# A change to a kernel

A Trainium2 kernel in raw Bass. Each change is traced through the code before it is run; then its result is given, and at the end why.

## The inputs

From the reference program:

~~~python
D_MODEL = 1024
BATCH = 1
SEQ = 1024
DEPTH = 1
D_MIX = D_MODEL
N_BRANCH = 3
LRU_HEADS = 4
LRU_BLOCK = D_MIX // LRU_HEADS
LRU_CONV_WIDTH = 4
LRU_C = 8.0
HGRN_HEADS = 8
HGRN_DK = D_MIX // HGRN_HEADS
HGRN_DV = D_MIX // HGRN_HEADS
HGRN_CHUNK = 64
GATE_CLIP = 30.0
CONF_WIDTH = 31
MEM_LEN = 256
XA_HEADS = 4
XA_HEAD_DIM = D_MODEL // XA_HEADS
D_FF = 4 * D_MODEL
EPS = 1e-6
IN_SPLIT_SIZES = (D_MIX, D_MIX,
                  D_MIX, D_MIX, D_MIX, D_MIX,
                  D_MIX, D_MIX,
                  N_BRANCH * D_MODEL)
N_IN = sum(IN_SPLIT_SIZES)
kernel_name = "hybrid_rglru_hgrn2_conformer_block"
~~~

The reference program's inputs, by name, type and shape:

~~~text
x: float32 [1, 1024, 1024]
mem: float32 [1, 256, 1024]
hgrn_lower_bounds: float32 [1, 1024]
norm_pre_mix: float32 [1, 1024]
norm_post_mix: float32 [1, 1024]
w_in: float32 [1, 1024, 11264]
lru_conv_w: float32 [1, 4, 1024]
lru_conv_b: float32 [1, 1024]
lru_wx: float32 [1, 4, 256, 256]
lru_bx: float32 [1, 1024]
lru_wa: float32 [1, 4, 256, 256]
lru_ba: float32 [1, 1024]
lru_lambda: float32 [1, 1024]
hgrn_norm_g: float32 [1, 128]
conf_dw_w: float32 [1, 31, 1024]
conf_dw_b: float32 [1, 1024]
conf_ln_g: float32 [1, 1024]
conf_ln_b: float32 [1, 1024]
w_branch: float32 [1, 3, 1024, 1024]
w_mix_out: float32 [1, 1024, 1024]
norm_pre_xa: float32 [1, 1024]
norm_post_xa: float32 [1, 1024]
mem_norm_g: float32 [1, 1024]
xa_wq: float32 [1, 1024, 1024]
xa_wkv: float32 [1, 1024, 2048]
xa_wo: float32 [1, 1024, 1024]
norm_pre_mlp: float32 [1, 1024]
norm_post_mlp: float32 [1, 1024]
mlp_w1: float32 [1, 1024, 4096]
mlp_w2: float32 [1, 4096, 1024]
~~~

## The kernel

This version passes the check below. Parts that the changes do not touch are left out, as marked.

~~~python
from contextlib import ExitStack
import concourse.bass as bass
from concourse import mybir
F32 = mybir.dt.float32
F32R = mybir.dt.float32r
U8 = mybir.dt.uint8
ACT = mybir.ActivationFunctionType
ALU = mybir.AluOpType
AX_X = mybir.AxisListType.X
P = 128
D = 1024
T = 1024
M = 256
KB = D // P
HALF = T // 2
# ... lines 16 to 21 stand in the diff
CLIP = 30.0
LRU_C = 8.0
DK_SCALE = float(P) ** -0.5
XA_HEADS = 4
XA_SCALE = float(D // XA_HEADS) ** -0.5
MT = M // P
# ... lines 28 to 30 left out
LRU_W = 16
CONF_W = LRU_W + LW
# ... lines 33 to 56 left out
class Steps:
    def __init__(self, eng, sem):
        self.eng, self.sem, self.base, self.k = eng, sem, 0, 0
    def at(self, ins):
        ins.then_inc(self.sem, 1)
        self.k += 1
        return self.base + self.k
    def wait(self, value):
        self.eng.wait_ge(self.sem, value)
    def loop(self, per, start=0):
        self.per, self.start, self.before = per, start, self.base + self.k
    def body(self, i):
        self.base, self.k = self.before + (i - self.start) * self.per, 0
    def end(self, n):
# ... lines 71 to 76 left out
def first(i):
    return type(i) is int and i == 0
def build(nc, xT, memT, wall, lru_gates, params, masks, ident_in, out):
    with ExitStack() as ctx:
        def sem(name):
            return ctx.enter_context(nc.semaphore(name))
        def sems(name, n=2):
            return [sem(f"{name}{i}") for i in range(n)]
        origin = -(-nc.sbuf_base // 64) * 64
        def at(name, offset, shape, dt=F32):
            return nc.alloc_sbuf_tensor_at(name, shape, dt, offset=origin + offset)
        ROW = T * 4
# ... lines 89 to 95 stand in the diff
        WGT = 1472 + 4 * KB * NP + 512 + 64
        w_raw = at("w_raw", WGT, [P, 2, KB, P])
        w_hi = at("w_hi", WGT + 2 * ROW, [P, 2, KB, P], F32R)
        w_lo = at("w_lo", WGT + 4 * ROW, [P, 2, KB, P], F32R)
        w_kv = at("w_kv", WGT + 2 * ROW, [P, 4, KB, P])
        KV_SLOT = (0, 2, 1, 3)
        M0 = N_CONF // 2
        HT = WGT + 6 * ROW
# ... lines 104 to 106 left out
        CONV = HT + 16 * ROW
        PAD = CW - 1
        UB = (T + PAD + 2) * 4
        ub = [at(f"ub{p}", CONV + p * UB, [P, T + PAD]) for p in range(2)]
# ... lines 111 to 116 stand in the diff
        kv_sb = [at(f"kv{i}", CONV + 2 * i * ROW, s, F32R) for i, s in
                 enumerate(([P, KB, M], [P, KB, M], [P, MT, D], [P, MT, D]))]
        macc = [at(f"macc{h}", CONV + h * 4 * ROW, [P, KB, HALF]) for h in range(2)]
        gst = [at(f"gst{i}", ARENA + (18 + i) * ROW, [P, 2, HALF]) for i in range(2)]
        cdev = at("cdev", HT + 8 * ROW, [P, KB, T])
# ... lines 122 to 128 stand in the diff
        k_t = at("k_t", ARENA + 12 * ROW, [P, 2, M])
        m_rt = at("m_rt", ARENA + 12 * ROW + 2 * M * 4, [P, MT])
        m_id = at("m_id", ARENA + 13 * ROW, [P, MT, P])
        mem_sq = at("mem_sq", ARENA + 14 * ROW, [P, KB, M])
        x_acc = at("x_acc", ARENA + 16 * ROW, [P, T])
        x_r = at("x_r", ARENA + 17 * ROW, [P, T])
        m_acc = at("m_acc", ARENA + 18 * ROW, [P, M])
        m_r = at("m_r", ARENA + 18 * ROW + 1024, [P, M])
# ... lines 137 to 147 left out
        lg_lo = at("lg_lo", L + 8 * ROW, [P, 2, 2, 2 * P], F32R)
        lgx = at("lgx", L + 9 * ROW, [P, 2, T])
        lga = at("lga", L + 11 * ROW, [P, 2, T])
        lsq = at("lsq", L + 13 * ROW, [P, 2, T])
# ... lines 152 to 163 stand in the diff
        hg["oc"] = at("hg_oc", CONV + 2 * UB + ROW, [P, T])
        hg["rt"] = at("hg_rt", CONV + 2 * UB + 2 * ROW, [P, T])
        yb_hi = [at(f"yb_hi{s}", ARENA + s * 8 * ROW, [P, KB, HALF], F32R) for s in range(2)]
        yb_lo = [at(f"yb_lo{s}", ARENA + s * 8 * ROW + 4 * ROW, [P, KB, HALF], F32R) for s in range(2)]
        yst = [at(f"yst{i}", ARENA + (16 + i) * ROW, [P, 2, HALF]) for i in range(2)]
        nt = [at(f"nt{i}", ARENA + (17 - i) * ROW, [P, 2, HALF]) for i in range(2)]
        xs_mix = at("xs_mix", ARENA + 8 * ROW, [P, 4, 2, HALF])
# ... lines 171 to 183 left out
        ps = [ctx.enter_context(nc.psum_tensor(f"ps{u}", [P, T], F32)) for u in range(2)]
        xa = ctx.enter_context(nc.psum_tensor("xa", [P, T], F32))
        xb = ctx.enter_context(nc.psum_tensor("xb", [P, T], F32))
# ... lines 187 to 211 left out
        def one(d, t):
            return d[bass.ds(t, 1)].rearrange("t p n -> p (t n)")
        par_in, ident_loaded, mask_in, mem_in = sem("par_in"), sem("ident_loaded"), sem("mask_in"), sems("mem_in")
# ... lines 215 to 221 left out
        evac = sems("evac")
# ... lines 223 to 230 left out
        conv_done, conv_stored, glu_stored, glu_loaded = sem("conv_done"), sem("conv_stored"), sem("glu_stored"), sems("glu_loaded")
# ... lines 232 to 235 left out
        hsig, hsigq, hsigg, diag_done, lv_ready, lv_done, lv_free = (
            sem(s) for s in ("hsig", "hsigq", "hsigg", "diag_done", "lv_ready", "lv_done", "lv_free"))
        vtr_done, vtok_done, kr_ready, ktr_done, krt_done, ds_done, state_ready = (
            sem(s) for s in ("vtr_done", "vtok_done", "kr_ready", "ktr_done", "krt_done", "ds_done", "state_ready"))
        out_done, osq_done, oc_done, hstat_done, hrt_done, hy_ready, hy_stored, hy_free = (
            sem(s) for s in ("out_done", "osq_done", "oc_done", "hstat_done", "hrt_done", "hy_ready", "hy_stored", "hy_free"))
# ... lines 242 to 254 left out
        q_hi_done, kv_loaded = sem("q_hi_done"), sem("kv_loaded")
        sc_done, nmax_ready, exp_done, p_ready, tr_done, pt_hi_done, pt_split, pv_done, o_hi_done, o_split = (
            sem(s) for s in ("sc_done", "nmax_ready", "exp_done", "p_ready", "tr_done", "pt_hi_done", "pt_split",
# ... lines 258 to 263 stand in the diff
            def mm3(out, wh, wl, xh, xl, start, stop):
                nc.tensor.matmul(out, wh, xh, start=start, stop=False)
                nc.tensor.matmul(out, wh, xl, start=False, stop=False)
# ... lines 267 to 270 left out
            def product(u, out, hi, lo, cols=slice(None)):
                for k in range(KB):
                    mm = mm3(out, w_hi[:, u, k], w_lo[:, u, k], hi[:, k, cols], lo[:, k, cols], k == 0, k == KB - 1)
                return mm
# ... lines 275 to 281 left out
            def half_pair(m, r, hi, lo, between=None):
                for u in range(2):
# ... lines 284 to 287 left out
                    product(u, half_bank(u, r), hi, lo).then_inc(mm_done, 1)
# ... lines 289 to 292 left out
            def keys_tile(n):
                slot = KV_SLOT[n % 4]
                pe.wait_ge(kvw_loaded[slot], 16 * (n // 4 + 1))
                if n >= 4:
                    pe.wait_ge(evac[n % 2], n // 2 - 1)
                for k in range(KB):
                    if n == 0 and k % 4 == 0:
                        pe.wait_ge(mem_scaled, k // 4 + 1)
                    mm = nc.tensor.matmul(key_bank(n), w_kv[:, slot, k], mem_g[:, k], start=k == 0, stop=k == KB - 1)
                mm.then_inc(mm_done, 1)
            def values_tile(n):
                slot, group, pair = KV_SLOT[n % 4], (n - KB) // 4, n % 4
                pe.wait_ge(kvw_loaded[slot], 16 * (n // 4 + 1))
                for mt in range(MT):
                    if n == KB:
                        pe.wait_ge(evac[mt], KB // 2)
                    for k in range(2):
                        mm = nc.tensor.matmul(ps[mt][:, group * HALF:(group + 1) * HALF],
# ... lines 311 to 313 left out
                mm.then_inc(mm_done, 1)
            keys_tile(0)
            pe.wait_ge(mem_acc_done, 1)
            nc.tensor.matmul(xa[:, 0:M], ones[:], m_acc[:], start=True, stop=True).then_inc(mem_stat, 1)
# ... lines 318 to 320 left out
            for n in range(2):
                cols = slice(n * HALF, (n + 1) * HALF)
                mm = nc.tensor.matmul(xb[:, cols], ones[:], x_acc[:, cols], start=True, stop=True)
            mm.then_inc(x_stat, 1)
# ... lines 325 to 330 left out
            with pe.Fori(0, KB // 2) as b:
# ... lines 332 to 338 left out
                for p in range(2):
                    for g, acc in enumerate((xa, xb)):
                        if p:
                            pe.wait_ge(lgate_done, 4 * b + g + 1)
                        for n in range(2):
                            cols = slice(n * HALF, (n + 1) * HALF)
                            for k in range(2):
                                w = slice(p * P, (p + 1) * P)
                                mm = mm3(acc[:, cols], lg_hi[:, g, k, w], lg_lo[:, g, k, w],
# ... lines 348 to 353 stand in the diff
                return mm
# ... lines 355 to 385 stand in the diff
                    cols = slice(n * HALF, (n + 1) * HALF)
                    mm = nc.tensor.matmul(xa[:, cols], ones[:], hg["osq"][:, cols], start=True, stop=True)
                mm.then_inc(hstat_done, 1)
            def tiles_beside_tail(m, h):
                take(m, 0)
                half_of(0, 0)
                level(h - 1, LEVELS)
# ... lines 393 to 400 left out
            for h in runs(pe, KB):
# ... lines 402 to 410 left out
                if not first(h):
                    pe.wait_ge(oc_done, h)
                per_chunk(NCH, lambda c, ch: nc.tensor.matmul(
                    xb[:, ch], hg["k"][:, ch], hg["q"][:, ch], start=True, stop=True)).then_inc(diag_done, 1)
# ... lines 415 to 427 left out
                per_chunk(NCH, lambda c, ch: nc.tensor.transpose(xa[:, ch], hg["vt"][:, ch], ident[:])).then_inc(vtr_done, 1)
# ... lines 429 to 432 left out
            def all_tokens_sum(acc, ready, count, done):
                pe.wait_ge(ready, count)
                for n in range(2):
                    cols = slice(n * HALF, (n + 1) * HALF)
                    mm = nc.tensor.matmul(xa[:, cols], ones[:], acc[:, cols], start=True, stop=True)
# ... lines 438 to 472 left out
            def scores(h, hd):
                for st in range(ST):
# ... lines 475 to 477 left out
                    bank = xb[:, (c % 2) * HALF:(c % 2) * HALF + M]
                    rows = slice(st * P, (st + 1) * P)
                    for k in range(2):
                        t = 2 * hd + k
                        mm = mm3(bank, yb_hi[h][:, t, rows], yb_lo[h][:, t, rows], kh[:, t], kl[:, t], k == 0, k == 1)
                    mm.then_inc(sc_done, 1)
            def probs_turn(h, hd):
                i = h * XA_HEADS + hd
                pe.wait_ge(p_ready, ST * (i + 1))
                for mt in range(MT):
                    for st in range(ST):
                        at0 = mt * HALF + st * P
                        mm = nc.tensor.transpose(xa[:, at0:at0 + P], prob[i % 2][:, st, mt * P:(mt + 1) * P], ident[:])
                mm.then_inc(tr_done, 1)
            def values(h, hd):
# ... lines 493 to 499 left out
                for dt in range(2):
                    t = 2 * hd + dt
                    for mt in range(MT):
                        w = slice(t * P, (t + 1) * P)
                        mm = mm3(spare[dt], vh[:, mt, w], vl[:, mt, w], pt_hi[:, mt], pt_lo[:, mt], mt == 0, mt == MT - 1)
# ... lines 505 to 535 left out
        def _(dve):
            v = nc.vector
            s = Steps(dve, dve_step)
            def done(ins):
                s.wait(s.at(ins))
# ... lines 541 to 547 left out
            def add(out, a, b):
                return v.tensor_tensor(out, a, b, ALU.add)
            def mul(out, a, b):
                return v.tensor_tensor(out, a, b, ALU.mult)
# ... lines 552 to 563 left out
            for i in range(2):
                dve.wait_ge(mem_in[i], 16)
                rows = slice(4 * i, 4 * i + 4)
                v.tensor_tensor(mem_g[:, rows], mem[:, rows],
                                der[:, NEG + NEG_GAINS.index(G_MEM), rows].rearrange("p (k o) -> p k o", o=1).to_broadcast([P, 4, M]),
                                ALU.mult).then_inc(mem_scaled, 1)
            dve.wait_ge(mem_sq_done, 2)
            v.tensor_reduce(m_acc[:], mem_sq[:].rearrange("p k m -> p m k"), AX_X, ALU.add).then_inc(mem_acc_done, 1)
            dve.wait_ge(mem_rt, 1)
            done(newton(m_r[:], m_acc[:], xa[:, 0:M], 1.0 / D))
            def token_scales():
                dve.wait_ge(ident_loaded, 16)
                for mt in range(MT):
                    done(mul(m_id[:, mt], m_r[:, mt * P:(mt + 1) * P], ident[:]))
                v.tensor_reduce(m_rt[:], m_id[:], AX_X, ALU.add).then_inc(mem_normed, 1)
                for gain in NEG_GAINS[1:]:
                    done(negated(gain))
# ... lines 581 to 588 stand in the diff
                done(sub(LB, TM, TM))
                affine(LB1, LB, -1.0, 1.0)
                done(v.tensor_scalar(TZ, TW, 2.0, None, ALU.add))
                done(v.reciprocal(TZ, TZ))
                done(mul(TZ, TW, TZ))
                done(mul(TZ2, TZ, TZ))
                done(v.tensor_scalar(TP, TZ2, 1.0 / 15.0, None, ALU.mult))
# ... lines 596 to 601 left out
            def keys_scaled(n):
# ... lines 603 to 606 left out
                mul(k_t[:, n % 2], key_bank(n), m_r[:]).then_inc(k_scaled, 1)
# ... lines 608 to 610 left out
            def square_sums(k):
                dve.wait_ge(xsq_done, k + 1)
                if k == 0:
                    ins = v.tensor_copy(x_acc[:], xsq[:, 0])
                else:
                    dve.wait_ge(xacc_done, k)
                    ins = add(x_acc[:], x_acc[:], xsq[:, k % 2])
                ins.then_inc(xacc_done, 1)
# ... lines 619 to 649 left out
            def conv_taps(src, c, taps, base):
                for j in taps:
                    w = pc(c, CONF_W + j)
                    acc = cacc[j % 2][:]
                    if j == CW - 1:
                        s.wait(base + j - 1)
                        ins = v.scalar_tensor_tensor(cout[:], src[:, j:j + T], w, acc, ALU.mult, ALU.add)
                    elif j >= 2:
                        s.wait(base + j - 1)
                        ins = v.scalar_tensor_tensor(acc, src[:, j:j + T], w, acc, ALU.mult, ALU.add)
                    elif j == 0:
                        ins = affine(acc, src[:, 0:T], w, pc(c, CONF_B))
                    else:
                        ins = v.tensor_scalar(acc, src[:, j:j + T], w, None, ALU.mult)
# ... lines 664 to 684 left out
            for i in runs(dve, KB // 2 - 1):
# ... lines 686 to 695 left out
                last = conv_taps(ub[0], 2 * i, range(16, CW), base)
# ... lines 697 to 704 left out
            with dve.Fori(0, KB // 2) as b:
# ... lines 706 to 710 left out
                for p in range(2):
# ... lines 712 to 714 left out
                    for j in range(1, LW):
                        ins = v.scalar_tensor_tensor(lxc[:, p], lxb[p][:, j:j + T], pc(c, LRU_W + j), lxc[:, p], ALU.mult, ALU.add)
                        if j < LW - 1:
                            done(ins)
                    ins.then_inc(xc_ready, 1)
# ... lines 720 to 723 left out
                for p in range(2):
                    dve.wait_ge(lgate_done, 4 * b + 2 * p + 2)
                    ca = der[:, 2, bass.ds(2 * b + p, 1)]
                    v.tensor_scalar(lga[:, p], lga[:, p], ca, -1e-6, ALU.mult, ALU.min).then_inc(la_ready, 1)
                    gated.append(s.at(mul(lgx[:, p], lgx[:, p], lxc[:, p])))
                for p in range(2):
                    dve.wait_ge(ldec_done, 2 * b + p + 1)
                    v.scalar_tensor_tensor(ltanh[:, p], lsq[:, p], 1.0, ltanh[:, p], ALU.add, ALU.mult).then_inc(lm_ready, 1)
                for p in range(2):
                    dve.wait_ge(lmult_done, 2 * b + p + 1)
                    s.wait(gated[p])
                    done(mul(lgx[:, p], lgx[:, p], lsq[:, p]))
                    s.wait(s.at(v.tensor_tensor_scan(lga[:, p], ldec[:, p], lgx[:, p], 0.0, ALU.mult, ALU.add)))
# ... lines 737 to 773 stand in the diff
                if first(h):
                    w = pc(c, CONF_W + i)
                    if i == 0:
                        dve.wait_ge(glu_loaded[0], 16)
                        s.at(affine(late[0][:], ub[1][:, 0:T], w, pc(c, CONF_B)))
                    else:
                        s.at(v.tensor_scalar(late[1][:], ub[1][:, 1:1 + T], w, None, ALU.mult))
                    return
                if i < 2:
                    s.wait(s.base)
                else:
                    s.wait(late_step[i - 2])
                acc = late[i % 2][:]
                j = 4 * h - 2 + i
                late_step[i] = s.at(v.scalar_tensor_tensor(acc, ub[1][:, bass.ds(j, T)], par[:, c, bass.ds(CONF_W + j, 1)], acc,
                                                           ALU.mult, ALU.add))
            late_step = {}
            def states(h):
                dve.wait_ge(ylru_stored, 16 * KB // 2)
                dve.wait_ge(ds_done, h)
# ... lines 794 to 801 stand in the diff
            def gated_output(h, m):
                dve.wait_ge(evac[1], m)
                dve.wait_ge(oc_done, h)
                return s.at(v.scalar_tensor_tensor(gg[:], gg[:], -1.0, hg["oc"][:], ALU.mult, ALU.mult))
            def normed_output(h, gated):
                dve.wait_ge(hrt_done, h)
                done(newton(hg["rt"][:], hg["nw"][:], xa[:], 1.0 / P))
                s.wait(gated)
                mul(gg[:], gg[:], hg["rt"][:]).then_inc(hy_ready, 1)
            def head(h):
                m = N_HG // 2 + 2 * h
                if not first(h):
                    scores_out(h - 1, LEVELS)
# ... lines 815 to 825 stand in the diff
                lb, lb1 = (der[:, i, bass.ds(h, 1)] for i in (0, 1))
                dve.wait_ge(hsig, 2 * h + 2)
# ... lines 828 to 840 stand in the diff
                dve.wait_ge(ylru_stored, 16 * KB // 2)
                queries(h, 2, last)
                if not first(h):
                    normed_output(h, gated)
                dve.wait_ge(diag_done, h + 1)
                v.tensor_tensor(hg["attn"][:].rearrange("p (n c) -> p n c", c=CHUNK), xb[:].rearrange("p (n c) -> p n c", c=CHUNK),
                                ident[:].rearrange("p (o c) -> p o c", o=1).to_broadcast([P, NCH, CHUNK]), ALU.mult).then_inc(lv_free, 1)
                dve.wait_ge(lv_free, (LEVELS + 1) * h + 1)
# ... lines 849 to 855 stand in the diff
                dve.wait_ge(hy_free, h + 1)
                v.scalar_tensor_tensor(gg[:], ps[1][:], pc(h, HG_G), sp_[:], ALU.mult, ALU.mult).then_inc(evac[1], 1)
                s.wait(widen(h, LEVELS))
                mul(hg["kr"][:], k[:], b[:]).then_inc(kr_ready, 1)
                scores_out(h, LEVELS - 1)
# ... lines 861 to 867 stand in the diff
            s.end(KB)
            scores_out(KB - 1, LEVELS)
            states(KB)
            last = s.base + s.k
            s.wait(last)
            c = KB - 2
            last = s.at(v.scalar_tensor_tensor(late[0][:], ub[1][:, CW - 1:CW - 1 + T], pc(c, CONF_W + CW - 1), late[0][:],
                                               ALU.mult, ALU.add))
# ... lines 876 to 878 left out
            def centred(p):
# ... lines 880 to 884 left out
                for u in range(2):
                    mul(yst[p % 2][:, u], cdev[:, 2 * j + u, cols], crs[:, cols]).then_inc(y_pre, 1)
# ... lines 887 to 892 left out
            for i in range(KB // 2):
                dve.wait_ge(glu_loaded[1 - i % 2], 16 * ((i + 1) // 2) + 16)
                cout_free(i + KB // 2, True)
                last = conv_taps(ub[i % 2], 2 * i + 1, range(CW), s.base + s.k)
# ... lines 897 to 917 left out
            for q in range(24):
# ... lines 919 to 921 left out
                slot = gst[q % 2]
# ... lines 923 to 967 left out
            def residual(c, j):
                h = c % 2
                pair = xx[h][:, 2 * j:2 * j + 2]
                if c < 4:
# ... lines 972 to 974 left out
                    both = rn[h][:].rearrange("p (o n) -> p o n", o=1).to_broadcast([P, 2, HALF])
                    last = s.at(mul(pair, pair, both))
                else:
                    for u in range(2):
                        t = 2 * j + u
                        last = s.at(scaled(xx[h][:, t], xx[h][:, t], par[:, t, G_POST_MLP:G_POST_MLP + 1], rn[h][:]))
# ... lines 981 to 983 left out
            def pre_low(c, j):
                h, gain = c % 2, (G_PRE_XA, G_PRE_MLP)[c // 2]
                hi, lo = ((hx_hi, hx_lo), (yb_hi, yb_lo))[c // 2]
                for u in range(2):
                    t = 2 * j + u
                    dve.wait_ge(hn_hi_done, KB * c + t + 1)
                    ins = v.scalar_tensor_tensor(lo[h][:, t], xx[h][:, t], par[:, t, gain:gain + 1], hi[h][:, t].bitcast(F32),
# ... lines 991 to 1114 left out
            for h in range(2):
                m0 = (N_MLP + h * 2 * FFB * KB) // 2
                for kind, b in MLP_ORDER:
# ... lines 1118 to 1131 left out
                    elif b:
                        wait_sum(m0)
                        for j in range(KB // 2):
# ... lines 1135 to 1138 left out
                            else:
                                done(add(sums[h], sums[h], sqm[:, 0]))
                                ins = add(sums[h] if j < 3 else nacc[h][:], sums[h], sqm[:, 1])
# ... lines 1142 to 1148 left out
        def _(act):
            a = nc.scalar
            s = Steps(act, act_step)
            def done(ins):
                s.wait(s.at(ins))
            def copy(out, x, scale=1.0):
                return a.activation(out, x, ACT.Copy, scale=scale)
# ... lines 1156 to 1197 left out
            def gelu(m, p):
                act.wait_ge(mm_done, 2 * m + p + 3)
                a.activation(lgel[:, p], ps[p][:], ACT.Gelu_apprx_tanh).then_inc(evac[p], 1)
            s.loop(2)
            for b in runs(act, KB // 2):
                s.body(b)
                m = N_LRU // 2 + 2 * b
                for p in range(2):
                    act.wait_ge(mm_done, 2 * m + p + 1)
                    copy(lxb[p][:, LW - 1:], ps[p][:]).then_inc(evac[p], 1)
                if not first(b):
                    act.wait_ge(ylru_ready, 2 * b)
                for p in range(2):
                    act.wait_ge(xc_ready, 2 * b + p + 1)
                    copy(lxc_hi[:, p], lxc[:, p]).then_inc(xc_hi_done, 1)
# ... lines 1213 to 1219 left out
                for p in range(2):
# ... lines 1221 to 1223 left out
                    a.activation(lsq[:, p], ldec[:, p], ACT.Square).then_inc(ldec_done, 1)
# ... lines 1225 to 1228 left out
            s.end(KB // 2)
            def state_keys(h):
                act.wait_ge(ktr_done, h)
                last = (NCH - 1) * CHUNK
                copy(hg["krt"][:, 0:last], xa[:, 0:last]).then_inc(krt_done, 1)
# ... lines 1234 to 1241 stand in the diff
            def head(h):
                m = N_HG // 2 + 2 * h
                if not first(h):
                    state_keys(h)
                act.wait_ge(evac[0], m + 1)
                for out_, sign in ((hg["sp"], 1.0), (hg["sn"], -1.0)):
                    a.activation(out_[:], hg["zc"][:], ACT.Sigmoid, scale=sign).then_inc(hsig, 1)
                if not first(h):
                    output(h)
                act.wait_ge(mm_done, 2 * m + 2)
                a.activation(hg["qs"][:], ps[1][:], ACT.Sigmoid).then_inc(hsigq, 1)
# ... lines 1253 to 1259 stand in the diff
                act.wait_ge(vtr_done, h + 1)
                copy(hg["vtok"][:], xa[:]).then_inc(vtok_done, 1)
            act.wait_ge(glu_stored, 16 * (KB // 2 + 1))
            head(0)
            s.loop(1, start=1)
# ... lines 1265 to 1269 left out
            def branch_high(p):
                idx, j = divmod(p, 4)
                y = yst[p % 2]
                if BR_ORDER[idx][0] == 2:
                    for u in range(2):
                        act.wait_ge(y_pre, KB * BR_ORDER[idx][1] + 2 * j + u + 1)
                        c = 2 * j + u
                        last = s.at(a.activation(y[:, u], y[:, u], ACT.Silu, bias=pc(c, CONF_LB), scale=pc(c, CONF_G)))
                    s.wait(last)
                else:
                    act.wait_ge(y_loaded[p % 2], 16 * (p // 2 + 1))
                copy(yb_hi[idx % 2][:, 2 * j:2 * j + 2], y[:]).then_inc(y_hi_done, 1)
            for i in range(4):
                for r in range(3):
                    for u, buf in enumerate((sigb, gbuf)):
# ... lines 1285 to 1290 left out
                        a.activation(buf[:], ps[u][:], ACT.Sigmoid).then_inc(evac[u], 1)
# ... lines 1292 to 1404 left out
            def exponentials(i):
                if i >= 2:
                    act.wait_ge(tr_done, i - 1)
                for st in range(ST):
                    c = ST * i + st
                    bank = xb[:, (c % 2) * HALF:(c % 2) * HALF + M]
# ... lines 1411 to 1476 left out
        def _(pool):
            nc.gpsimd.memset(small[:, 12:13], 0.0).then_inc(w_high, 1)
            pool.wait_ge(w_high, 1)
            for i in runs(pool, (N_END - N_CONF) // 2):
                m = M0 + i
                for u in range(2):
                    pool.wait_ge(w_loaded[u], 16 * i + 16)
                    pool.wait_ge(mm_done, 2 * m + u - 1 if not first(i) else 2 * m + 2 * u - 2)
                    nc.gpsimd.tensor_tensor(small[:, 13:14], small[:, 12:13], small[:, 12:13], ALU.add)
                    nc.gpsimd.tensor_scalar(w_hi[:, u], w_raw[:, u], 1.0, 1.0, ALU.mult, ALU.mult).then_inc(w_high, 1)
# ... lines 1487 to 1489 left out
        def _(sp):
            def weights(m, u, shift=0):
                if type(m) is not int or m > M0:
                    sp.wait_ge(w_split, 2 * (m - M0) + u - 1)
                sp.dma_start(w_raw[:, u], wall[bass.ds(2 * m + u - shift, 1)].rearrange("o p n -> p (o n)")).then_inc(w_loaded[u], 16)
# ... lines 1495 to 1500 left out
            def kv_weights(n):
                slot = KV_SLOT[n % 4]
                if n >= 4:
                    sp.wait_ge(mm_done, n - 3)
                sp.dma_start(w_kv[:, slot], wall[n:n + 1].rearrange("o p n -> p (o n)")).then_inc(kvw_loaded[slot], 16)
# ... lines 1506 to 1511 left out
            kv_weights(1)
            sp.dma_start(ident[:], ident_in).then_inc(ident_loaded, 16)
            for n in range(2, 4):
# ... lines 1515 to 1521 stand in the diff
                sp.wait_ge(evac[1], N_CONF // 2 + 2 * i)
                sp.dma_start(one(glu_d, i - 1), ub[1][:, PAD:]).then_inc(glu_stored, 16)
                sp.wait_ge(conv_done, i)
                sp.dma_start(one(conv_d, 2 * i - 2), cout[:]).then_inc(conv_stored, 16)
# ... lines 1526 to 1536 left out
            def lru_store(b):
                sp.wait_ge(ylru_ready, 2 * b)
                sp.dma_start(lru_d[bass.ds(2 * b - 2, 2)].rearrange("t p n -> p t n"), lgel[:]).then_inc(ylru_stored, 16)
            for b in runs(sp, KB // 2):
# ... lines 1541 to 1543 left out
                if first(b):
                    sp.wait_ge(evac[1], N_LRU // 2)
                    sp.dma_start(one(glu_d, KB // 2 - 1), ub[1][:, PAD:]).then_inc(glu_stored, 16)
                    sp.wait_ge(glu_stored, 16 * KB // 2)
                    sp.dma_start(one(glu_d, KB // 2), ub[0][:, PAD:]).then_inc(glu_stored, 16)
                else:
                    sp.wait_ge(lg_split, b)
                sp.dma_start(lg_raw[:].rearrange("p g k n -> p (g k n)"), one(lru_gates, b)).then_inc(lg_loaded, 16)
                if not first(b):
                    lru_store(b)
            def hgrn_store(h):
                sp.wait_ge(hy_ready, h)
                sp.dma_start(one(hgrn_d, h - 1), hg["gg"][:]).then_inc(hy_stored, 16)
                sp.wait_ge(hy_stored, 16 * h)
            sp.sem_inc(hy_free, 1)
            for h in runs(sp, KB):
                m = N_HG // 2 + 2 * h
                for q in range(4):
# ... lines 1562 to 1567 stand in the diff
                    hgrn_store(h)
                    sp.sem_inc(hy_free, 1)
            def gate_store(m):
                for u, buf in enumerate((sigb, gbuf)):
                    sp.wait_ge(evac[u], m)
                    sp.dma_start(one(gate_d, 2 * m - 2 + u - N_GATE), buf[:]).then_inc(gate_stored[u], 16)
# ... lines 1574 to 1578 left out
            def odd_conv_store(i):
                sp.wait_ge(conv_done, KB // 2 + i)
                sp.dma_start(one(conv_d, 2 * i - 1), cout[:]).then_inc(conv_stored, 16)
            def load_glu(i):
                sp.dma_start(ub[i % 2][:, PAD:], one(glu_d, i)).then_inc(glu_loaded[1 - i % 2], 16)
            sp.wait_ge(evac[1], N_GATE // 2 - 1)
            load_glu(0)
            for g in range(12):
# ... lines 1587 to 1595 left out
                if g == 2:
                    sp.wait_ge(conv_done, KB // 2)
                    sp.dma_start(one(conv_d, KB - 2), cout[:]).then_inc(conv_stored, 16)
# ... lines 1599 to 1646 left out
def kernel(x, mem, hgrn_lower_bounds, norm_pre_mix, norm_post_mix, w_in, lru_conv_w, lru_conv_b, lru_wx, lru_bx,
# ... lines 1648 to 1677 left out
    params = np.empty((P, KB, NP), f32)
    for j, v in ((G_PRE_MIX, norm_pre_mix), (G_POST_MIX, norm_post_mix), (G_PRE_XA, norm_pre_xa),
                 (G_POST_XA, norm_post_xa), (G_PRE_MLP, norm_pre_mlp), (G_POST_MLP, norm_post_mlp),
                 (G_MEM, mem_norm_g), (HLB, hgrn_lower_bounds), (LRU_B, lru_conv_b), (LRU_BX, lru_bx),
                 (LRU_BA, lru_ba), (LRU_LAM, lru_lambda), (CONF_B, conf_dw_b), (CONF_G, conf_ln_g),
                 (CONF_LB, conf_ln_b)):
        params[:, :, j] = np.asarray(v)[0].reshape(KB, P).T
    params[:, :, HG_G] = np.asarray(hgrn_norm_g)[0][:, None]
# ... lines 1686 to 1692 stand in the diff
    nc = bacc.Bacc("TRN2", target_bir_lowering=False, num_devices=1)
    handles = {k: nc.dram_tensor(k, list(a.shape), F32, kind="ExternalInput").ap()
               for k, a in arrays.items()}
    out = nc.dram_tensor("out", [D, T], F32, kind="ExternalOutput").ap()
    build(nc, *handles.values(), out)
    res = run_bass_kernel_spmd(nc, [arrays], core_ids=[0])
    return np.ascontiguousarray(res.results[0]["out"].T)[None]
~~~

## The check

Each version is built for the chip and then run in the instruction-level simulator with its race detector on. The run must end, and the outputs must be finite and agree with the reference within bounds. A version can fail by a data race, a semaphore race, a deadlock, NaN or inf, wrong values, a read of memory that it has not written, or a refusal by the build. The simulator fills memory that was never written with NaN and refuses most reads of bytes that still belong to an earlier tile.

## Change 1, to the kernel above

~~~diff
--- before.py
+++ after.py
@@ -16,6 +16,7 @@
 CHUNK = 128
 NCH = T // CHUNK
 LEVELS = 7
+TIME_ORDER = (0, 1, 2, 3, 7, 6, 5, 4)
 CW, LW = 31, 4
 FFB = 4
 EPS = 1e-6
@@ -89,7 +90,6 @@
         HROW = HALF * 4
         ident = at("ident", 0, [P, P])
         ones = at("ones", 512, [P, P])
-        lvmask = at("lvmask", 1024, [P, LEVELS, CHUNK // 2], U8)
         par = at("par", 1472, [P, KB, NP])
         der = at("der", 1472 + 4 * KB * NP, [P, 16, KB])
         small = at("small", 1472 + 4 * KB * NP + 512, [P, 16])
@@ -111,6 +111,8 @@
         sigb = at("sigb", CONV + 2 * UB, [P, T])
         cout = at("cout", CONV + 2 * UB + 3 * ROW, [P, T])
         gbuf = at("gbuf", CONV + 2 * UB + 4 * ROW, [P, T])
+        lvmask = at("lvmask", CONV + 2 * UB + 3 * ROW, [P, LEVELS, HALF], U8)
+        lvmask_in = at("lvmask_in", CONV + 2 * UB + 3 * ROW, [P, LEVELS * HALF // 4])
         cmu = at("cmu", CONV + 2 * UB + 5 * ROW, [P, T])
         crs = at("crs", CONV + 2 * UB + 6 * ROW, [P, T])
         ARENA = CONV + 2 * UB + 7 * ROW
@@ -122,7 +124,6 @@
         assert 5 * ROW <= 2 * UB + 3 * ROW
         xx = [at(f"xx{h}", CONV + h * 4 * ROW, [P, KB, HALF]) for h in range(2)]
         sqm = at("sqm", ARENA - ROW, [P, 2, HALF])
-        mask_f = at("mask_f", ARENA + 19 * ROW, [P, LEVELS, CHUNK // 2])
         x_sb = at("x_sb", ARENA, [P, KB, T])
         mem = at("mem", ARENA + 8 * ROW, [P, KB, M])
         mem_g = at("mem_g", ARENA + 10 * ROW, [P, KB, M])
@@ -152,12 +153,13 @@
         lgel = at("lgel", L + 15 * ROW, [P, 2, T])
         TOP = L + 17 * ROW
         assert origin + TOP <= nc.sbuf_usable_end, (origin + TOP, nc.sbuf_usable_end)
-        names = ("zc", "sp", "sn", "f", "b", "k", "q", "qp2", "kp0", "kp1", "vt", "vtok", "gg", "attn",
+        names = ("zc", "sp", "sn", "f", "b", "k", "q", "qp2", "kp", "kp2", "vt", "vtok", "gg", "attn",
                  "kr", "krt", "qpf", "state", "osq")
         hg = {}
         for i, name in enumerate(names):
             hg[name] = at(f"hg_{name}", ARENA + i * ROW, [P, T])
         hqp = [at(f"hg_qp{i}", ARENA + (7, 19)[i // 2] * ROW + i % 2 * HROW, [P, HALF]) for i in range(4)]
+        hkp = [at(f"hg_kp{i}", ARENA + (8 + i // 2) * ROW + i % 2 * HROW, [P, HALF]) for i in range(3)]
         hg["qs"] = at("hg_qs", CONV, [P, T])
         hg["nw"] = at("hg_nw", CONV + 2 * UB + 6 * ROW, [P, T])
         assert ROW <= UB
@@ -258,6 +260,11 @@
                              "pv_done", "o_hi_done", "o_split"))
         ffsq_done, ff_hi_done, ff_split, ysq_done = (sem(s) for s in ("ffsq_done", "ff_hi_done", "ff_split", "ysq_done"))
         out_stored = sem("out_stored")
+        def pairs(x, at0, step, n, skip, c, one=1):
+            x = x[:]
+            return bass.AP(x.tensor, x.offset + at0, [x.ap[0], [step, 2], [skip, n], [one, c]])
+        def turned(x, n):
+            return x[:, 0:HALF] if n == 0 else x[:, HALF:T][:, ::-1]
         block = ctx.enter_context(nc.Block())
         @block.tensor
         def _(pe):
@@ -348,6 +355,11 @@
                                          lxc_hi[:, k, cols], lxc_lo[:, k, cols], k == 0, k == 1)
                         mm.then_inc(lmm_done, 1)
                 half_of(1, 1).then_inc(mm_done, 1)
+            def in_order(n, product):
+                for i in range(n):
+                    c = TIME_ORDER[i]
+                    mm = product(slice(i * CHUNK, (i + 1) * CHUNK), slice(c * CHUNK, (c + 1) * CHUNK))
+                return mm
             def per_chunk(n, product):
                 for c in range(n):
                     mm = product(c, slice(c * CHUNK, (c + 1) * CHUNK))
@@ -355,31 +367,30 @@
             def level(h, l):
                 pe.wait_ge(lv_ready, LEVELS * h + l)
                 pe.wait_ge(lv_free, (LEVELS + 1) * h + max(l - 1, 1))
-                keys = hg["k"] if l == 1 else hg[f"kp{l % 2}"]
-                for c in range(NCH):
+                for c in range(NCH // 2):
                     w = CHUNK // 2
-                    at0 = (l % 2) * HALF + c * w
-                    mm = nc.tensor.matmul(xb[:, at0:at0 + w], keys[:, c * CHUNK:(c + 1) * CHUNK],
-                                          hqp[l % 4][:, c * w:(c + 1) * w], start=True, stop=True)
+                    mm = nc.tensor.matmul(pairs(xb, (l % 2) * HALF + c * w, HALF // 2, 1, w, w)[:, :, 0],
+                                          hkp[l % 3][:, c * CHUNK:(c + 1) * CHUNK],
+                                          pairs(hqp[l % 4], c * w, HALF // 2, 1, w, w)[:, :, 0], start=True, stop=True)
                 mm.then_inc(lv_done, 1)
             def keys_turn(h):
                 pe.wait_ge(kr_ready, h)
                 pe.wait_ge(vtok_done, h)
-                per_chunk(NCH - 1, lambda c, ch: nc.tensor.transpose(xa[:, ch], hg["kr"][:, ch], ident[:])).then_inc(ktr_done, 1)
+                in_order(NCH - 1, lambda slot, ch: nc.tensor.transpose(xa[:, slot], hg["kr"][:, ch], ident[:])).then_inc(ktr_done, 1)
             def chunk_states(h):
                 pe.wait_ge(krt_done, h)
-                per_chunk(NCH - 1, lambda c, ch: nc.tensor.matmul(
-                    xa[:, ch], hg["krt"][:, ch], hg["vtok"][:, ch], start=True, stop=True)).then_inc(ds_done, 1)
+                in_order(NCH - 1, lambda slot, ch: nc.tensor.matmul(
+                    xa[:, slot], hg["krt"][:, slot], hg["vtok"][:, ch], start=True, stop=True)).then_inc(ds_done, 1)
             def head_output(h):
                 pe.wait_ge(lv_free, (LEVELS + 1) * h)
                 pe.wait_ge(state_ready, h)
-                def product(c, ch):
-                    mm = nc.tensor.matmul(xb[:, ch], hg["vtok"][:, ch], hg["attn"][:, ch], start=True, stop=c == 0)
-                    if c:
-                        before = slice((c - 1) * CHUNK, c * CHUNK)
+                def product(slot, ch):
+                    mm = nc.tensor.matmul(xb[:, ch], hg["vtok"][:, ch], hg["attn"][:, ch], start=True, stop=slot.start == 0)
+                    if slot.start:
+                        before = slice(slot.start - CHUNK, slot.start)
                         mm = nc.tensor.matmul(xb[:, ch], hg["state"][:, before], hg["qpf"][:, ch], start=False, stop=True)
                     return mm
-                per_chunk(NCH, product).then_inc(out_done, 1)
+                in_order(NCH, product).then_inc(out_done, 1)
             def head_stat(h):
                 pe.wait_ge(osq_done, h)
                 for n in range(2):
@@ -581,8 +592,6 @@
             def derived():
                 LB, LB1, CA, TE, TW, TZ, TZ2, TP, TM, TR = (der[:, i] for i in range(10))
                 sub(TM, par[:, :, HLB], par[:, :, HLB]).then_inc(consts_ready, 1)
-                dve.wait_ge(mask_in, 16)
-                v.tensor_copy(lvmask[:], mask_f[:])
                 dve.wait_ge(exps_ready, 1)
                 done(v.reciprocal(TR, TE))
                 done(mul(TM, TE, TR))
@@ -737,37 +746,40 @@
                     dve.wait_ge(evac[p], m + 2)
                     mul(lgel[:, p], lga[:, p], lgel[:, p]).then_inc(ylru_ready, 1)
             s.end(KB // 2)
-            def sides(t, c):
-                both = t[:].rearrange("p (n two c) -> p n two c", two=2, c=c)
-                return both[:, :, 0], both[:, :, 1]
-            def all_blocks(x, c):
-                return x.to_broadcast([P, HALF // c, c])
+            def left(x, c):
+                return pairs(x, 0, HALF + c, HALF // 2 // c, 2 * c, c)
+            def right(x, c):
+                return pairs(x, c, HALF - c, HALF // 2 // c, 2 * c, c)
+            def left_end(x, c):
+                return pairs(x, c - 1, HALF + 1, HALF // 2 // c, 2 * c, c, 0)
+            def right_end(x, c):
+                return pairs(x, 2 * c - 1, HALF + 1 - 2 * c, HALF // 2 // c, 2 * c, c, 0)
+            def packed(x, c):
+                return pairs(x, 0, HALF // 2, HALF // 2 // c, c, c)
+            def merged(x, c):
+                return pairs(x, 0, c, HALF // 2 // c, 2 * c, c)
             zc, sp_, sn, f, b, k, q, gg = (hg[x] for x in ("zc", "sp", "sn", "f", "b", "k", "q", "gg"))
             def queries(h, l, last):
                 c = 2 ** (l - 1)
                 s.wait(last)
                 if l > 1:
-                    mul(sides(hg[f"kp{l % 2}"], c)[0], sides(k, c)[0], sides(b, c)[0])
-                mul(hqp[l % 4][:].rearrange("p (n c) -> p n c", c=c), sides(q, c)[1], sides(f, c)[1]).then_inc(lv_ready, 1)
+                    mul(merged(hkp[l % 3], c), left(k, c), left(b, c))
+                mul(packed(hqp[l % 4], c), right(q, c), right(f, c)).then_inc(lv_ready, 1)
             def widen(h, l):
                 c = 2 ** (l - 1)
-                bl, _ = sides(b, c)
-                fl, fr = sides(f, c)
                 dve.wait_ge(lv_ready, LEVELS * h + l)
                 if l == 1:
-                    done(v.tensor_copy(bl, fr))
+                    done(v.tensor_copy(left(b, c), right(f, c)))
                 else:
-                    done(mul(bl, bl, all_blocks(fr[:, :, c - 1:c], c)))
-                return s.at(mul(fr, fr, all_blocks(fl[:, :, c - 1:c], c)))
+                    done(mul(left(b, c), left(b, c), right_end(f, c)))
+                return s.at(mul(right(f, c), right(f, c), left_end(f, c)))
             def scores_out(h, l):
                 c = 2 ** (l - 1)
                 dve.wait_ge(lv_done, LEVELS * h + l)
                 dve.wait_ge(lv_free, (LEVELS + 1) * h + l)
                 v.memset(small[:, 14:15], 0.0)
-                chunks = hg["attn"][:].rearrange("p (ch n two c) -> p ch n two c", ch=NCH, two=2, c=c)
-                mask = lvmask[:, l - 1].rearrange("p (o n c) -> p o n c", o=1, c=c).to_broadcast([P, NCH, CHUNK // 2 // c, c])
-                bank = xb[:, (l % 2) * HALF:(l % 2 + 1) * HALF].rearrange("p (ch n c) -> p ch n c", ch=NCH, c=c)
-                v.copy_predicated(chunks[:, :, :, 1], mask, bank).then_inc(lv_free, 1)
+                bank = xb[:, (l % 2) * HALF:(l % 2 + 1) * HALF]
+                v.copy_predicated(right(hg["attn"], c), packed(lvmask[:, l - 1], c), packed(bank, c)).then_inc(lv_free, 1)
             late = (sigb, gbuf)
             def late_tap(h, i):
                 c = KB - 2
@@ -794,8 +806,9 @@
                 done(v.tensor_copy(hg["state"][:, 0:CHUNK], xa[:, 0:CHUNK]))
                 for c in range(1, NCH - 1):
                     ch = slice(c * CHUNK, (c + 1) * CHUNK)
+                    end = TIME_ORDER[c] * CHUNK + (CHUNK - 1 if c < NCH // 2 else 0)
                     ins = v.scalar_tensor_tensor(hg["state"][:, ch], hg["state"][:, (c - 1) * CHUNK:c * CHUNK],
-                                                 f[:, (c + 1) * CHUNK - 1:(c + 1) * CHUNK], xa[:, ch], ALU.mult, ALU.add)
+                                                 f[:, end:end + 1], xa[:, ch], ALU.mult, ALU.add)
                     if c < NCH - 2:
                         done(ins)
                 ins.then_inc(state_ready, 1)
@@ -815,11 +828,12 @@
                 for i in range(2):
                     late_tap(h, i)
                 dve.wait_ge(mm_done, 2 * m + 1)
-                v.tensor_scalar(zc[:], ps[0][:], CLIP, -CLIP, ALU.min, ALU.max).then_inc(evac[0], 1)
+                for n in range(2):
+                    ins = v.tensor_scalar(zc[:, n * HALF:(n + 1) * HALF], turned(ps[0], n), CLIP, -CLIP, ALU.min, ALU.max)
+                ins.then_inc(evac[0], 1)
                 if first(h):
-                    for t in ("b", "kp0", "kp1"):
-                        last = s.at(v.memset(hg[t][:], 1.0))
-                    s.wait(last)
+                    dve.wait_ge(mask_in, 16)
+                    s.wait(s.at(v.memset(b[:], 1.0)))
                 else:
                     states(h)
                     dve.wait_ge(state_ready, h)
@@ -828,13 +842,17 @@
                 done(v.scalar_tensor_tensor(f[:], sn[:], lb, sp_[:], ALU.mult, ALU.add))
                 s.at(v.tensor_scalar(f[:], f[:], 1.0, None, ALU.min))
                 s.at(v.tensor_scalar(k[:], sn[:], lb1, 0.0, ALU.mult, ALU.max))
-                last = s.at(v.memset(sides(b, 1)[1], 1.0))
+                s.at(v.tensor_scalar(merged(hkp[1], 1), left(sn, 1), lb1, 0.0, ALU.mult, ALU.max))
+                last = s.at(v.memset(right(b, 1), 1.0))
                 if not first(h):
                     for i in range(2, 4):
                         late_tap(h, i)
                     gated = gated_output(h, m)
                 dve.wait_ge(hsigq, h + 1)
-                v.scalar_tensor_tensor(q[:], ps[1][:], DK_SCALE, hg["qs"][:], ALU.mult, ALU.mult).then_inc(evac[1], 1)
+                for n in range(2):
+                    ins = v.scalar_tensor_tensor(q[:, n * HALF:(n + 1) * HALF], turned(ps[1], n), DK_SCALE, turned(hg["qs"], n),
+                                                 ALU.mult, ALU.mult)
+                ins.then_inc(evac[1], 1)
                 dve.wait_ge(evac[1], m + 1)
                 queries(h, 1, last)
                 last = widen(h, 1)
@@ -849,7 +867,7 @@
                 for l in range(2, LEVELS):
                     last = widen(h, l)
                     if l > 2:
-                        dve.wait_ge(lv_done, LEVELS * h + l - 1)
+                        dve.wait_ge(lv_done, LEVELS * h + l - 2)
                     queries(h, l + 1, last)
                     scores_out(h, l - 1)
                 dve.wait_ge(hsigg, h + 1)
@@ -861,7 +879,7 @@
                 s.at(mul(hg["qpf"][:], q[:], f[:]))
             dve.wait_ge(ylru_ready, KB)
             head(0)
-            s.loop(32, start=1)
+            s.loop(33, start=1)
             with dve.Fori(1, KB) as h:
                 s.body(h)
                 head(h)
@@ -1234,8 +1252,12 @@
             def output(h):
                 act.wait_ge(ylru_stored, 16 * KB // 2)
                 act.wait_ge(out_done, h)
-                a.activation(hg["osq"][:], xb[:], ACT.Square).then_inc(osq_done, 1)
-                copy(hg["oc"][:], xb[:]).then_inc(oc_done, 1)
+                for n in range(2):
+                    ins = a.activation(hg["osq"][:, n * HALF:(n + 1) * HALF], turned(xb, n), ACT.Square)
+                ins.then_inc(osq_done, 1)
+                for n in range(2):
+                    ins = copy(hg["oc"][:, n * HALF:(n + 1) * HALF], turned(xb, n))
+                ins.then_inc(oc_done, 1)
             def output_norm(h):
                 act.wait_ge(hstat_done, h)
                 rsqrt(hg["rt"][:], hg["nw"][:], xa[:], 1.0 / P).then_inc(hrt_done, 1)
@@ -1253,7 +1275,9 @@
                 if not first(h):
                     output_norm(h)
                 act.wait_ge(mm_done, 2 * m + 3)
-                copy(hg["vt"][:], ps[0][:]).then_inc(evac[0], 1)
+                for n in range(2):
+                    ins = copy(hg["vt"][:, n * HALF:(n + 1) * HALF], turned(ps[0], n))
+                ins.then_inc(evac[0], 1)
                 act.wait_ge(lv_ready, LEVELS * h + 1)
                 act.wait_ge(mm_done, 2 * m + 4)
                 a.activation(hg["sp"][:], ps[1][:], ACT.Sigmoid).then_inc(hsigg, 1)
@@ -1515,7 +1539,6 @@
                 kv_weights(n)
             for i in range(2):
                 sp.dma_start(x_sb[:, 4 * i:4 * i + 4], xT[i * HALF:(i + 1) * HALF].rearrange("(k p) n -> p k n", p=P)).then_inc(x_in[i], 16)
-            sp.dma_start(mask_f[:], masks).then_inc(mask_in, 16)
             for n in range(4, 2 * KB):
                 kv_weights(n)
             def conf_store(i):
@@ -1562,6 +1585,8 @@
                     weights_of(m, q)
                 if first(h):
                     lru_store(KB // 2)
+                    sp.wait_ge(conv_stored, 16 * (KB // 2 - 1))
+                    sp.dma_start(lvmask_in[:], masks).then_inc(mask_in, 16)
                     sp.wait_ge(glu_stored, 16 * (KB // 2 + 1))
                     sp.dma_start(ub[1][:, PAD:], one(glu_d, KB // 2)).then_inc(glu_loaded[0], 16)
                 else:
@@ -1686,7 +1711,9 @@
     params[:, :, LRU_W:CONF_W] = np.asarray(lru_conv_w)[0].reshape(LW, KB, P).transpose(2, 1, 0)
     params[:, :, CONF_W:] = np.asarray(conf_dw_w)[0].reshape(CW, KB, P).transpose(2, 1, 0)
     j, r = np.arange(CHUNK)[:, None], np.arange(CHUNK // 2)[None]
-    masks = np.stack([(j // (2 * c) == r // c) & (j % (2 * c) < c) for c in (2 ** l for l in range(LEVELS))], 1).astype(f32)
+    masks = np.stack([np.stack([(j // (2 * c) == r // c) & ((j % (2 * c) < c) == first) for first in (True, False)], 1)
+                      for c in (2 ** l for l in range(LEVELS))], 1)
+    masks = np.repeat(masks[:, :, :, None], NCH // 2, 3).astype(np.uint8).reshape(P, -1).view(f32)
     arrays = dict(xT=np.ascontiguousarray(np.asarray(x)[0].T), memT=np.ascontiguousarray(np.asarray(mem)[0].T),
                   wall=np.ascontiguousarray(wall), lru_gates=np.ascontiguousarray(gates), params=params,
                   masks=np.ascontiguousarray(masks), ident_in=np.eye(P, dtype=f32))
~~~

### Trace

**Step 1, the hunks.**
- `TIME_ORDER = (0,1,2,3,7,6,5,4)` is new.
- `lvmask` leaves offset 1024. It becomes `[P, 7, 512]` U8 at CONV+2·UB+3·ROW, the bytes of `cout`, with `lvmask_in` as an F32 alias. `mask_f` goes.
- `names`: `kp`, `kp2` replace `kp0`, `kp1`. Three half-row `hkp` buffers sit at ARENA rows 8 and 9.
- `pairs` and `turned` are new access patterns.
- PE: `in_order`; `level` runs 4 matmuls instead of 8; turns, states and output go by slot.
- DVE: the mask copy goes; new `left`, `right`, `left_end`, `right_end`, `packed`, `merged`; `states` takes another `f` column; `zc` and `q` are written in two instructions; one extra `s.at`; `lv_done` wait `l - 2`; loop 33.
- ACT: `osq`, `oc`, `vt` in two instructions each.
- SP: the mask load moves to head 0. Host: new mask bytes.

**Step 2, the layout.** `turned(x,1)` is `x[:, HALF:T][:, ::-1]`, so position 512+j holds time 1023-j. Position chunk 7 (896..1023) holds times 639..512, time chunk 4. Position chunk 4 holds time chunk 7. `TIME_ORDER` matches. `zc`, `q` and `vt` are all turned, and `q` turns both `ps[1]` and `qs`. `sp` for the gate stays natural, and `osq`, `oc` turn `xb` back, so `gg * oc` pairs natural with natural.

**Step 3, the side patterns.** For block 2c, `left` starts at 0 and at 0+512+c; the reversed half's earlier times are its upper positions, as needed. `right` starts at c and 512. `left_end` is c-1 and c-1+513 = 512+c, the latest time of that left side. `right_end` is 2c-1 and 512. For c=64: `left_end` 63 and 576, `right_end` 127 and 512, n=4, skip 128. For c=1: `left` reaches 513+510 = 1023. All stay in the row. Each has one partition dim and three free dims, the rank that the old predicated copy already had.

**Step 4, is the recurrence still right?** Level 1: `hkp[1]` gets max(sn·lb1, 0) at left positions, the value of `k` there. `right(b,1)` is 1 and `left(b,1)` becomes `right(f,1)`. `right(f)` is multiplied by `left_end(f)`. Later levels repeat this with disjoint read and write sides. After level 7, `b` runs to the chunk end and `f` from its start, in time order.

**Step 5, the packed matmul.** `merged` puts the forward left block at 2cn and the reversed left block at 2cn+c. Those are the in-chunk key positions of each half, so output partition equals key position. Trip c=0 of `level` reads `hkp[:, 0:128]` and queries 0..63 and 256..319, writing the same bank columns. Trip 3 covers 192..255 and 448..511. The whole bank is written, within 512 fp32 columns and one bank. Cross-half products are finite.

**Step 6, the mask.** The inner stack gives [128,2,64], the outer [128,7,2,64], and the repeat [128,7,2,4,64]: 3584 bytes, 896 floats, equal to `LEVELS * HALF // 4`. Row order is half, chunk, query, which `packed` reads as 2·n·c. The first half wants `j % 2c < c`, the second the opposite, as Step 5 requires. Does a byte pattern form a NaN? Bytes are 0 or 1 only, so no. 3584 bytes fit in the row of `cout`.

**Step 7, who else owns the bytes of `cout`?** The three even convolutions are stored before: `runs(dve, KB // 2 - 1)` gives three, so `conv_stored` reaches 48. SP waits `16 * (KB // 2 - 1)` = 48 before the load. The Trainium skill says only the full count means that all data moved, and this is the full count of the three. Each store waited `conv_done`. The next printed store from `cout` is `conv_d, KB - 2`, after the heads; late taps use `sigb` and `gbuf`. The line that writes `cout` then is left out, but it follows `scores_out(KB - 1, LEVELS)` on DVE.

**Step 8, can the moved load deadlock?** DVE waits `mask_in` in head 0 after `late_tap(0,0)`, which already waits `glu_loaded[0]`. SP issues the mask load before that `glu` load, so DVE's progress already needed SP to pass it. The added SP wait needs only conformer stores issued earlier. No cycle arises. The first mask read, `scores_out(0, 1)`, comes after the wait.

**Step 9, reuse of `hkp` and `hqp`.** `queries(h, l+1)` now waits `7h + l - 2`. Key slot (l+1)%3 was last read by level l-2: exactly covered. Query slot (l+1)%4 was last read by l-3: covered. l=6 writes `hkp[1]` for level 7 and waits for level 4. l=2 writes `hkp[0]`, last used by level 6 of the previous head. The early write of `hkp[1]` in head h follows `scores_out(h - 1, LEVELS)`, which waited for level 7, and 7%3 = 1. Level 2 writes `hkp[2]`, used by level 5 before. Level 1 reads after `lv_ready`, incremented after `s.wait(last)` with `last` later than the `hkp[1]` write.

**Step 10, score banks.** `level` l waits `8h + max(l-1,1)`, so `scores_out(l-2)` has left the same bank of `xb`. DVE reads bank (l-1)%2 while PE writes l%2. Level 1 waits for the diagonal product to be read. No shared bank.

**Step 11, states.** Slots 0..6 take chunks 0,1,2,3,7,6,5. `krt` and `xa` are by slot, `vtok` by chunk. `end` for slot 4 is 7·128+0 = 896, the latest time of that chunk; for slot 3 it is 511. Output slot 7 handles chunk 4 with state slot 6. Each accumulating pair finishes before the next `start=True` in its bank.

**Step 12, counts and split writes.** One added `s.at` inside the non-first body turns 32 into 33; the changed memset is under `first(h)`. The split `zc`, `q`, `osq`, `oc`, `vt` signal on the second instruction only. VectorE and ScalarE are strict FIFO by the Trainium skill's TensorE page, and `queries` already left its key product unsignalled before a signalled one. PSUM reads have one PSUM tensor input each. Negative unit step is named as legal for VectorE; for ScalarE the skill does not say.

**Step 13, names.** `hkp[2]` is named `hg_kp2`, and `names` also makes `hg_kp2`. Is a duplicate refused? The kernel that passes holds the same situation: `"qp2"` gives `hg_qp2` and so does `hqp[2]`, at different offsets. The builder demonstrably accepts that, so this closes.

**Step 14, weighing.** No fault was found in values, ordering or counts. The riskiest new access is the mask load over `cout`, closed by `sp.wait_ge(conv_stored, 16 * (KB // 2 - 1))`. What remains uncertain is the legality of the reversed slices and unseen users of that row. The forecast is a pass.

Verdict before the run: it passes the check (chance of passing: 84 in 100).

### Result

The version read memory that it had not written, or went out of bounds.

~~~text
RuntimeError: Attempt to read data for sbuf tensor lvmask_66 (id: 23) accessed memory that's potentially conflicting with
  - lvmask_in_67 (line 88, 
~~~

## Trying a fix

The message says that a read through `lvmask` touched bytes conflicting with `lvmask_in`; the rest is cut. Its line 88 belongs to the `lvmask_in` entry and is the `return` in `at`, where the tensor is placed. Both tensors start at `CONV + 2 * UB + 3 * ROW` and span 7·512 = 896·4 = 3584 bytes. SP's load fills them through `lvmask_in`; then `scores_out` reads `lvmask[:, l - 1]`, through which nothing was ever written. The change set this off by loading through the F32 name in place of the old `tensor_copy` into `lvmask`. A repair must write through the tensor that is read. Without a `.bitcast`, loading bytes straight into `lvmask` needs a U8 `masks` input, and no copy. No other printed placement that is read is filled only under another name.

~~~diff
--- before.py
+++ after.py
@@ -113,5 +113,4 @@
         gbuf = at("gbuf", CONV + 2 * UB + 4 * ROW, [P, T])
         lvmask = at("lvmask", CONV + 2 * UB + 3 * ROW, [P, LEVELS, HALF], U8)
-        lvmask_in = at("lvmask_in", CONV + 2 * UB + 3 * ROW, [P, LEVELS * HALF // 4])
         cmu = at("cmu", CONV + 2 * UB + 5 * ROW, [P, T])
         crs = at("crs", CONV + 2 * UB + 6 * ROW, [P, T])
@@ -1587,5 +1586,5 @@
                     lru_store(KB // 2)
                     sp.wait_ge(conv_stored, 16 * (KB // 2 - 1))
-                    sp.dma_start(lvmask_in[:], masks).then_inc(mask_in, 16)
+                    sp.dma_start(lvmask[:].rearrange("p l n -> p (l n)"), masks).then_inc(mask_in, 16)
                     sp.wait_ge(glu_stored, 16 * (KB // 2 + 1))
                     sp.dma_start(ub[1][:, PAD:], one(glu_d, KB // 2)).then_inc(glu_loaded[0], 16)
@@ -1714,10 +1713,10 @@
     masks = np.stack([np.stack([(j // (2 * c) == r // c) & ((j % (2 * c) < c) == first) for first in (True, False)], 1)
                       for c in (2 ** l for l in range(LEVELS))], 1)
-    masks = np.repeat(masks[:, :, :, None], NCH // 2, 3).astype(np.uint8).reshape(P, -1).view(f32)
+    masks = np.repeat(masks[:, :, :, None], NCH // 2, 3).astype(np.uint8).reshape(P, -1)
     arrays = dict(xT=np.ascontiguousarray(np.asarray(x)[0].T), memT=np.ascontiguousarray(np.asarray(mem)[0].T),
                   wall=np.ascontiguousarray(wall), lru_gates=np.ascontiguousarray(gates), params=params,
                   masks=np.ascontiguousarray(masks), ident_in=np.eye(P, dtype=f32))
     nc = bacc.Bacc("TRN2", target_bir_lowering=False, num_devices=1)
-    handles = {k: nc.dram_tensor(k, list(a.shape), F32, kind="ExternalInput").ap()
+    handles = {k: nc.dram_tensor(k, list(a.shape), U8 if k == "masks" else F32, kind="ExternalInput").ap()
                for k, a in arrays.items()}
     out = nc.dram_tensor("out", [D, T], F32, kind="ExternalOutput").ap()
~~~

The load now writes all 3584 bytes of each partition through `lvmask`, the name that `scores_out` reads, still after the three stores of `cout` and before `mask_in` is counted. Source and destination are both U8 of shape [128, 3584], so nothing is cast. No count or offset moves. The remaining risk is a byte-typed input at the host interface, or a later fault in the reversed patterns, which the stop at the first mask read may have hidden. Chance of passing: 85 in 100.

The patched version passed the check.

The run bears out that the refusal came from loading through `lvmask_in` and reading through `lvmask`; it also met no fault in the reversed patterns, which the first stop could have hidden, and the patched version was not run on a chip. The patch only quiets the check: the bytes loaded, their address and the waits around the load stay as they were, and only the second handle on the row is gone. It gives up the F32 type of `masks`. "Needs a U8 `masks` input" may be too strong: `.bitcast(F32)` on the destination is another candidate, though the printed code uses it only from F32R, which has the same width.

## Why change 1 failed

The rule is in the check's text: it refuses most reads of bytes that still belong to an earlier tile, and equal addresses do not make two handles one owner. Before the change, `v.tensor_copy(lvmask[:], mask_f[:])` wrote under the name that is read. The read stands behind `dve.wait_ge(mask_in, 16)`, and a DMA's full 16 means that its data landed, so on a chip the bytes would be the right ones; only the checker objects.

The trace in hindsight. Step 6 counted the bytes of `lvmask_in` and tested bit patterns, but never asked under which name those bytes are later read. Step 1 had already called it "an F32 alias". Step 7 asked who else owned the row, but never set `lvmask_in` against `lvmask`. The check's text on bytes that belong to an earlier tile, held against `sp.dma_start(lvmask_in[:], masks)` and `packed(lvmask[:, l - 1], c)`, pointed the other way. The code elsewhere changes type on one handle with `.bitcast(F32)`.

Step 14 closed the "riskiest new access" with `sp.wait_ge(conv_stored, 16 * (KB // 2 - 1))`, which orders the load after the stores of `cout` and says nothing of ownership. It left doubt on the reversed slices, which the patched version keeps.

To carry over. When a change loads bytes through one allocated SBUF handle and reads them through another at the same offset, look for a write under the name that is read. Semaphore order and matching byte counts do not satisfy this simulator's ownership check.
